# A change to a kernel

A Trainium2 kernel in Tile for eight cores. Each change is traced through the code before it is run; then its result is given, and at the end why.

## The inputs

From the reference program:

~~~python
D_MODEL = 1024
BATCH = 1
SEQ = 1024
DEPTH = 1
GRID_W = 64
CTX_LEN = 256
MIX_WIDTH = D_MODEL
POOL_WIDTH = MIX_WIDTH // 2
N_POOL_GROUPS = 4
POOL_GROUP_DIM = POOL_WIDTH // N_POOL_GROUPS
POOL_WINDOWS = (2, 4, 8, 16)
ATTN_WIDTH = MIX_WIDTH - POOL_WIDTH
N_HEADS = 8
HEAD_DIM = ATTN_WIDTH // N_HEADS
NA_KH = 8
NA_KW = 16
NA_QB = 16
NA_KB = 32
NA_NCB = GRID_W // NA_QB
D_FF = 4 * D_MODEL
N_MOD = 6
EPS = 1e-6
kernel_name = 'hybrid_pool_natten_dit_block'
_drawn_inputs = setup_float32
def setup_float32(seed: int = 0) -> dict:
    key = jax.random.key(0)
    ks = jax.random.split(key, 17)
    D = D_MODEL
    nrm = jax.random.normal
    return {
        'x': nrm(ks[0], (BATCH, SEQ, D), jnp.float32),
        'c': nrm(ks[1], (BATCH, D), jnp.float32),
        'ctx': nrm(ks[2], (BATCH, CTX_LEN, D), jnp.float32),
        'c_ctx': nrm(ks[3], (D,), jnp.float32),
        'w_mod': nrm(ks[4], (DEPTH, D, N_MOD * D), jnp.float32) * (0.5 * D ** -0.5),
        'b_mod': nrm(ks[5], (DEPTH, N_MOD * D), jnp.float32) * 0.02,
        'g_pre_mix': 1.0 + 0.1 * nrm(ks[6], (DEPTH, D), jnp.float32),
        'g_post_mix': 1.0 + 0.1 * nrm(ks[7], (DEPTH, D), jnp.float32),
        'g_pre_mlp': 1.0 + 0.1 * nrm(ks[8], (DEPTH, D), jnp.float32),
        'g_post_mlp': 1.0 + 0.1 * nrm(ks[9], (DEPTH, D), jnp.float32),
        'w_in': nrm(ks[10], (DEPTH, D, POOL_WIDTH + 3 * ATTN_WIDTH), jnp.float32) * D ** -0.5,
        'pool_w': nrm(ks[11], (DEPTH, N_POOL_GROUPS, POOL_GROUP_DIM, POOL_GROUP_DIM), jnp.float32) * POOL_GROUP_DIM ** -0.5,
        'pool_scale': 1.0 + 0.1 * nrm(ks[12], (DEPTH, POOL_WIDTH), jnp.float32),
        'rpb': 0.1 * nrm(ks[13], (DEPTH, N_HEADS, 2 * NA_KH - 1, 2 * NA_KW - 1), jnp.float32),
        'w_out': nrm(ks[14], (DEPTH, MIX_WIDTH, D), jnp.float32) * MIX_WIDTH ** -0.5,
        'w_mlp_in': nrm(ks[15], (DEPTH, D, D_FF), jnp.float32) * D ** -0.5,
        'w_mlp_out': nrm(ks[16], (DEPTH, D_FF, D), jnp.float32) * D_FF ** -0.5,
    }
def setup_float32(seed=0):
    import zlib
    import numpy as np
    out = dict(_drawn_inputs(seed))
    spreads = {}
    factors = {'rpb': 8.0}
    for name, (base, spread) in spreads.items():
        noise = np.random.default_rng([zlib.crc32(name.encode()), seed]).standard_normal(out[name].shape)
        drawn = base * np.exp(spread * noise) if base else spread * noise
        out[name] = __import__('jax').numpy.asarray(drawn.astype(out[name].dtype))
    for name, factor in factors.items():
        out[name] = (out[name] * factor).astype(out[name].dtype)
    return out
def setup_inputs():
    return {k: jnp.asarray(v).astype(jnp.bfloat16) for k, v in setup_float32(0).items()}
~~~

## The kernel

This version passes the check below.

~~~python
from concourse import mybir, bass
from concourse.replica_groups import get_cc_xor_peer_info
import numpy as np
import ml_dtypes
from contextlib import ExitStack
BF = mybir.dt.bfloat16
F32 = mybir.dt.float32
AF = mybir.ActivationFunctionType
OP = mybir.AluOpType
AX = mybir.AxisListType
BFNP = ml_dtypes.bfloat16
G8 = [list(range(8))]
NEG = -1.0e30
DBG = False
def input_shard_spec():
    return {
        "w_mlp_in": (None, None, "hbm"),
        "w_mlp_out": (None, "hbm", None),
        "rpb": (None, ("core_a", "core_b", "hbm"), None, None),
        "ctx": (None, ("core_a", "core_b", "hbm"), None),
    }
def _mask_tables():
    tok = np.arange(1024)
    row, col = tok // 64, tok % 64
    qh = np.zeros((64, 1024), np.float32)
    km = np.zeros((64, 1024), np.float32)
    for r in range(16):
        qh[r] = row == r
        rs = min(max(r - 4, 0), 8)
        km[r] = np.where((row >= rs) & (row < rs + 8), 0.0, NEG)
    grp = [0, 1, 2, 0]
    for n in range(4):
        kc0 = min(max(16 * n - 8, 0), 32)
        for qc in range(16):
            i = 16 + grp[n] * 16 + qc
            qg = 16 * n + qc
            qs = min(max(qg - 8, 0), 48)
            qh[i] += (col == qg)
            inblk = (col >= kc0) & (col < kc0 + 32)
            ok = (col >= qs) & (col < qs + 16)
            km[i] = np.where(inblk, np.where(ok, 0.0, NEG), km[i])
    qh = qh.reshape(64, 2, 8, 4, 16).transpose(0, 1, 3, 4, 2).reshape(64, 1024)
    return np.stack([qh, km]).astype(BFNP)
def _pool_tables():
    out = np.zeros((4, 128, 400), np.float32)
    for g, w in enumerate((2, 4, 8, 16)):
        lo = w // 2
        hi = w - 1 - lo
        B = np.zeros((1024, 1024), np.float32)
        for t in range(1024):
            s, e = max(t - lo, 0), min(t + hi + 1, 1024)
            B[s:e, t] = 1.0 / (e - s)
            B[t, t] -= 1.0
        out[g, :, 0:128] = B[0:128, 0:128]
        out[g, :, 128:256] = B[128:256, 128:256]
        out[g, :, 256:384] = B[896:1024, 896:1024]
        out[g, :, 384:392] = B[0:128, 128:136]
        out[g, :, 392:400] = B[256:384, 248:256]
    return out.astype(BFNP)
def kernel(tc, ins, outs):
    nc = tc.nc
    out = outs[0]
    V, S, P, T, SY = nc.vector, nc.scalar, nc.gpsimd, nc.tensor, nc.sync
    x, win, wmod = ins["x"], ins["w_in"], ins["w_mod"]
    pid = nc.partition_id()
    mask_d = nc.inline_tensor(_mask_tables(), name="mask_d")
    pool_d = nc.inline_tensor(_pool_tables(), name="pool_d")
    id_d = nc.inline_tensor(np.eye(128).astype(BFNP), name="id_d")
    def dbg(name, ap, dt=BF):
        if DBG:
            shp = [int(s) for s in ap.shape]
            d = nc.dram_tensor("dbg_" + name, shp, dt)
            SY.dma_start(out=d.ap() if hasattr(d, "ap") else d[tuple(slice(None) for _ in shp)], in_=ap)
    with tc.sbuf_pool(name="sb", bufs=1) as sb, tc.sbuf_pool(name="wk", bufs=3) as wk, ExitStack() as late_ps:
        ps1 = ExitStack()
        order = ExitStack()
        order.enter_context(tc.manual_schedule(engines={mybir.EngineType.PE, mybir.EngineType.DVE, mybir.EngineType.Activation}))
        pbig = ps1.enter_context(tc.psum_pool(name="pbig", bufs=2))
        psm = ps1.enter_context(tc.psum_pool(name="psm", bufs=4))
        def big(name):
            return pbig.tile([128, 2, 512], F32, name=name, tag="big")
        def sm(shape, dt, name):
            return psm.tile(shape, dt, name=name, tag="sm")
        def gated(i, g):
            if g is not None:
                tc.add_manual_dep(i.ins, g.ins.name, mybir.DependencyInfo(mybir.DependencyClass.Sync, mybir.DependencyReason.DATA), reason="order of the loads")
        ident = sb.tile([128, 128], BF, name="ident")
        crow = sb.tile([16, 128], BF, name="crow")
        xown = sb.tile([128, 1024], BF, name="xown")
        S.dma_start(out=crow[0:8, :], in_=ins["c"].rearrange("o (a p) -> (o a) p", p=128))
        SY.dma_start(out=xown[:], in_=x[0].rearrange("(q r t) d -> r q t d", q=4, r=8, t=32)[bass.ds(pid, 1)])
        S.dma_start(out=crow[8:16, :], in_=ins["c_ctx"].rearrange("(a p) -> a p", p=128))
        S.dma_start(out=ident[:], in_=id_d[:, :])
        wm1 = sb.tile([128, 8, 256], BF, name="wm1")
        SY.dma_start(out=wm1[:], in_=wmod[0, :, bass.ds(pid * 256, 256)].rearrange("(k p) n -> p k n", p=128))
        cown = sb.tile([32, 1024], BF, name="cown")
        SY.dma_start(out=cown[:], in_=ins["ctx"][0])
        vrow = sb.tile([84, 128], BF, name="vrow")
        SY.dma_start(out=vrow[0:48, :], in_=ins["b_mod"].rearrange("o (a p) -> (o a) p", p=128))
        SY.dma_start(out=vrow[48:56, :], in_=ins["g_pre_mix"].rearrange("o (a p) -> (o a) p", p=128))
        Esb = sb.tile([23, 64], BF, name="Esb")
        V.memset(Esb[:], 0.0)
        SY.dma_start(out=Esb[4:19, 16:47], in_=ins["rpb"][0, 0])
        wi = sb.tile([128, 8, 256], BF, name="wi")
        for i, base in enumerate((512, 0, 1024, 1536)):
            SY.dma_start(out=wi[:, :, 64 * i:64 * i + 64],
                         in_=win[0, :, bass.ds(pid * 64 + base, 64)].rearrange("(k p) n -> p k n", p=128))
        Ed = nc.dram_tensor("Ed", [23, 64], BF)
        Td = nc.dram_tensor("Td", [48, 736], BF)
        SY.dma_start(out=Ed[:, :], in_=Esb[:])
        for i, nm in enumerate(("g_post_mix", "g_pre_mlp", "g_post_mlp")):
            SY.dma_start(out=vrow[56 + 8 * i:64 + 8 * i, :], in_=ins[nm].rearrange("o (a p) -> (o a) p", p=128))
        SY.dma_start(out=vrow[80:84, :], in_=ins["pool_scale"].rearrange("o (a p) -> (o a) p", p=128))
        nhalf = sb.tile([128, 1], F32, name="nhalf")
        P.memset(nhalf[:], -0.5)
        epsb = sb.tile([128, 1], F32, name="epsb")
        P.memset(epsb[:], 1e-6)
        warm = sb.tile([128, 1], F32, name="warm")
        S.activation(warm[:], epsb[:], AF.Exp)
        kTc = sb.tile([128, 256], BF, name="kTc")
        P.memset(kTc[64:128, :], 0.0)
        def rstd_of(ss, n, name):
            b_ = sb.tile([n, 2], F32, name=name + "_b")
            V.tensor_scalar(b_[:, 0:1], ss[:, 0:1], 1.0 / 1024, 1e-6, OP.mult, OP.add)
            V.scalar_tensor_tensor(b_[:, 1:2], ss[:, 1:2], 1.0 / 1024, b_[:, 0:1], OP.mult, OP.add)
            rs = sb.tile([n, 1], F32, name=name + "_rs")
            P.tensor_tensor(rs[:], b_[:, 1:2], nhalf[0:n, :], OP.pow)
            return rs
        def sumsq(src, n, name):
            ss = sb.tile([n, 2], F32, name=name + "_ss")
            jk = sb.tile([128, 2, 512], BF, name=name + "_jk", tag="jk")
            S.activation(jk[0:n, 0, :], src[:, 0:512], AF.Square, accum_out=ss[:, 0:1])
            V.scalar_tensor_tensor(jk[0:n, 1, :], src[:, 512:1024], 1.0, src[:, 512:1024], OP.mult, OP.mult, accum_out=ss[:, 1:2])
            return ss
        hot = sb.tile([128, 512], BF, name="hot", tag="yr")
        V.memset(hot[:], 1.0)
        phot = big("phot")
        def heat(n):
            for _ in range(n):
                T.matmul(phot[:, 0, :], lhsT=hot[:, 0:128], rhs=hot[:], start=True, stop=True)
        heat(5)
        pt = sm([128, 16], BF, "p_sil")
        T.transpose(pt[:], crow[:], ident[0:16, 0:16])
        heat(5)
        cf = sb.tile([128, 16], F32, name="cf")
        V.tensor_copy(cf[:], pt[:])
        cneg = sb.tile([128, 16], F32, name="cneg")
        V.tensor_scalar(cneg[:], cf[:], -1.0, 80.0, OP.mult, OP.min)
        cex = sb.tile([128, 16], F32, name="cex")
        S.activation(cex[:], cneg[:], AF.Exp)
        xss = sumsq(xown, 128, "nx")
        rx = rstd_of(xss, 128, "nx")
        V.tensor_scalar(cex[:], cex[:], 1.0, None, OP.add)
        V.reciprocal(cex[:], cex[:])
        sT = sb.tile([128, 2, 8], BF, name="sT")
        V.tensor_tensor(sT[:].rearrange("p a b -> p (a b)"), cex[:], cf[:], OP.mult)
        m1 = sb.tile([128, 4], F32, name="m1")
        m1all = sb.tile([128, 8, 4], F32, name="m1all")
        pm1 = sm([128, 2, 2], F32, "p_m1")
        for j in range(2):
            for k in range(8):
                T.matmul(pm1[:, j, :], lhsT=wm1[:, k, 128 * j:128 * j + 128], rhs=sT[:, :, k], start=(k == 0), stop=(k == 7))
        S.activation(m1[:], pm1[:].rearrange("p a b -> p (a b)"), AF.Copy)
        xn = sb.tile([128, 1024], BF, name="xn", tag="xa")
        V.tensor_scalar(xn[:], xown[:], rx[:, 0:1], None, OP.mult)
        xs = sb.tile([128, 4, 8, 32], BF, name="xs")
        for hf in range(2):
            p = sm([128, 8, 64], BF, "p_x")
            for k in range(8):
                T.transpose(p[:, k, :], xn[64 * hf:64 * hf + 64, 128 * k:128 * k + 128], ident[64 * hf:64 * hf + 64, 64 * hf:64 * hf + 64])
            for s_ in range(2):
                if hf == 0:
                    V.tensor_copy(xs[:, s_, :, :], p[:, :, 32 * s_:32 * s_ + 32])
                else:
                    gx = S.activation(xs[:, 2 + s_, :, :], p[:, :, 32 * s_:32 * s_ + 32], AF.Copy)
        vec = sb.tile([128, 84], F32, name="vec")
        pv = sm([128, 56], BF, "p_v")
        T.transpose(pv[:], vrow[0:56, :], ident[0:56, 0:56])
        V.tensor_copy(vec[:, 0:56], pv[:])
        heat(12)
        css = sumsq(cown, 32, "nc")
        rc = rstd_of(css, 32, "nc")
        xT = sb.tile([128, 4, 8, 8, 32], BF, name="xT", tag="xg")
        cT = sb.tile([128, 8, 8, 32], BF, name="cT")
        cs = sb.tile([128, 8, 32], BF, name="cs")
        qT = sb.tile([128, 1024], BF, name="qT")
        kT = sb.tile([128, 1024], BF, name="kT")
        for t, o in enumerate((15, 7, -1)):
            SY.dma_start(
                out=bass.AP(Td[:, :].tensor, t * 16 * 736, [[32, 23], [736, 16], [1, 32]]),
                in_=bass.AP(Ed[:, :].tensor, 16 + o, [[64, 23], [-1, 16], [1, 32]]))
        gated(SY.dma_start(out=qT[64:128, :], in_=mask_d[0, :, :]), gx)
        gated(SY.dma_start(out=kT[64:128, :], in_=mask_d[1, :, :]), gx)
        bias = sb.tile([128, 2, 3, 384], BF, name="bias")
        for a in range(2):
            for t in range(3):
                SY.dma_start(out=bias[:, a, t, :],
                             in_=bass.AP(Td[:, :].tensor, t * 16 * 736 + (11, 7)[a] * 32,
                                         [[736, 16], [-32, 8], [1, 384]]))
        ptab = sb.tile([128, 400], BF, name="ptab")
        with tc.collective(replica_groups=G8, shared_outs=[m1all[:], xT[:, 0], xT[:, 1], xT[:, 2], xT[:, 3], cT[:]], sems=6) as cc:
            cc.remote_dma_broadcast_einops(m1all[:], m1[:], remote_sem=cc.sems[0], repeat="R p f -> S p R f")
            for q in range(4):
                cc.remote_dma_broadcast_einops(xT[:, q].rearrange("p r k t -> p r (k t)"), xs[:, q].rearrange("p k t -> p (k t)"),
                                               remote_sem=cc.sems[1 + q], repeat="R p f -> S p R f")
            cc.wait_inc(cc.sems[0], 16, acquire=[m1all[:]])
            mm = sb.tile([128, 16, 2], F32, name="mm")
            V.tensor_tensor(mm[:], m1all[:].rearrange("p r (j v) -> p (r j) v", v=2),
                            vec[:, 0:16].rearrange("p (a o) -> p a o", o=1).to_broadcast([128, 16, 2]), OP.add)
            av = sb.tile([128, 8, 2], F32, name="av")
            V.scalar_tensor_tensor(av[:], mm[:, 8:16, :], 1.0,
                                   vec[:, 48:56].rearrange("p (a o) -> p a o", o=1).to_broadcast([128, 8, 2]), OP.add, OP.mult)
            wa = sb.tile([128, 8, 256], BF, name="wa")
            wc = sb.tile([128, 8, 128], BF, name="wc")
            for k in range(8):
                if k % 3 == 2:
                    S.activation(wa[:, k, :], wi[:, k, :], AF.Copy, scale=av[:, k, 0:1])
                else:
                    V.tensor_scalar(wa[:, k, :], wi[:, k, :], av[:, k, 0:1], None, OP.mult)
                if k == 0:
                    shb = sb.tile([128, 8, 2], BF, name="shb")
                    V.tensor_copy(shb[:], mm[:, 0:8, :])
            cn = sb.tile([32, 1024], BF, name="cn")
            V.tensor_scalar(cn[:], cown[:], rc[:, 0:1], None, OP.mult)
            psh = sm([128, 3], F32, "p_sh")
            for c_, (lo, vv) in enumerate(((0, 0), (128, 0), (128, 1))):
                for k in range(8):
                    T.matmul(psh[:, c_:c_ + 1], lhsT=wi[:, k, lo:lo + 128], rhs=shb[:, k, vv:vv + 1], start=(k == 0), stop=(k == 7))
            shf = sb.tile([128, 3], F32, name="shf")
            V.tensor_copy(shf[:], psh[:])
            for k in range(8):
                if k % 2:
                    S.activation(wc[:, k, :], wi[:, k, 128:256], AF.Copy, scale=av[:, k, 1:2])
                else:
                    P.tensor_scalar(wc[:, k, :], wi[:, k, 128:256], av[:, k, 1:2], None, OP.mult)
            for q in range(4):
                cc.wait_inc(cc.sems[1 + q], 16, acquire=[xT[:, q]])
            uT = sb.tile([128, 1024], BF, name="uT")
            vn = sb.tile([128, 4, 16, 32], BF, name="vn")
            VU = sb.tile([128, 4, 6, 64], BF, name="VU")
            Vc = sb.tile([128, 2, 64], BF, name="Vc")
            vTc = sb.tile([128, 256], BF, name="vTc")
            pps = {}
            def projB(q):
                pB = sm([128, 256], F32, "projB")
                for k in range(8):
                    T.matmul(pB[:], lhsT=wa[:, k, 128:256], rhs=xT[:, q, :, k, :], start=(k == 0), stop=(k == 7))
                S.activation(kT[0:64, 256 * q:256 * q + 256], pB[0:64, :], AF.Identity, bias=shf[0:64, 1:2])
                pv_ = pB[64:128, :]
                S.activation(vn[64:128, 0::3, 4 * q:4 * q + 4, :], pv_.rearrange("p (r n c) -> p n r c", n=2, c=32), AF.Identity, bias=shf[64:128, 1:2])
                for n in (1, 2):
                    S.activation(vn[64:128, n, 4 * q:4 * q + 4, :], pv_.rearrange("p (r c) -> p r c", c=64)[:, :, 16 * n - 8:16 * n + 24],
                                 AF.Identity, bias=shf[64:128, 1:2])
            def projA(q):
                pA = sm([128, 256], F32, "projA")
                for k in range(8):
                    T.matmul(pA[:], lhsT=wa[:, k, 0:128], rhs=xT[:, q, :, k, :], start=(k == 0), stop=(k == 7))
                V.tensor_scalar(qT[0:64, :].rearrange("p (a c r) -> p a r c", a=2, r=8)[:, q // 2, 4 * (q % 2):4 * (q % 2) + 4, :],
                                pA[0:64, :].rearrange("p (r c) -> p r c", c=64), shf[0:64, 0:1], 0.125, OP.add, OP.mult)
                V.tensor_scalar(uT[64:128, 256 * q:256 * q + 256], pA[64:128, :], shf[64:128, 0:1], None, OP.add)
            def trans(q):
                p = sm([128, 6, 64], BF, "p_vu")
                for n in range(4):
                    T.transpose(p[:, n, :], vn[64:128, n, 4 * q:4 * q + 4, :].rearrange("p a b -> p (a b)"), ident[64:128, 64:128])
                for b in range(2):
                    T.transpose(p[:, 4 + b, :], uT[64:128, 256 * q + 128 * b:256 * q + 128 * b + 128], ident[64:128, 64:128])
                V.tensor_copy(VU[:, q], p[:])
            projB(0)
            projA(0)
            p = sm([128, 8, 32], BF, "p_cx")
            for k in range(8):
                T.transpose(p[:, k, :], cn[:, 128 * k:128 * k + 128], ident[0:32, 0:32])
            V.tensor_copy(cs[:], p[:])
            cc.remote_dma_broadcast_einops(cT[:].rearrange("p r k t -> p r (k t)"), cs[:].rearrange("p k t -> p (k t)"),
                                           remote_sem=cc.sems[5], repeat="R p f -> S p R f")
            cc.wait_inc(cc.sems[5], 16, acquire=[cT[:]])
            projB(1)
            projA(1)
            trans(0)
            projB(2)
            projA(2)
            trans(1)
        gated(SY.dma_start(out=ptab[:], in_=pool_d[bass.ds(pid // 2, 1), :, :].rearrange("a p n -> p (a n)")), gx)
        wm2 = sb.tile([128, 8, 512], BF, name="wm2", tag="wa8")
        for k in range(4):
            gated(SY.dma_start(out=wm2[:, 2 * k:2 * k + 2, :],
                               in_=wmod[0, 256 * k:256 * k + 256, bass.ds(pid * 512 + 2048, 512)].rearrange("(k p) n -> p k n", p=128)), gx)
        pw = sb.tile([64, 8, 128], BF, name="pw")
        gated(SY.dma_start(out=pw[:], in_=ins["pool_w"][0].rearrange("g (h c) d -> c (g h) d", h=2)), gx)
        wo = sb.tile([128, 8, 1024], BF, name="wo")
        for k in range(4):
            gated(SY.dma_start(out=wo[:, 2 * k:2 * k + 2, :], in_=ins["w_out"][0, 256 * k:256 * k + 256, :].rearrange("(k p) n -> p k n", p=128)), gx)
        xres = sb.tile([128, 1024], BF, name="xres")
        xv = x[0].rearrange("(a r n q) d -> a n q r d", a=2, r=8, n=4, q=16)
        gated(SY.dma_start(out=xres[:], in_=xv[bass.ds(pid // 4, 1), bass.ds(pid % 4, 1)]), gx)
        pc = sm([128, 256], F32, "p_c")
        for k in range(8):
            T.matmul(pc[:], lhsT=wc[:, k, :], rhs=cT[:, :, k, :], start=(k == 0), stop=(k == 7))
        S.activation(kTc[0:64, :], pc[0:64, :], AF.Identity, bias=shf[0:64, 2:3])
        S.activation(vTc[64:128, :], pc[64:128, :], AF.Identity, bias=shf[64:128, 2:3])
        trans(2)
        def ctxV():
            p = sm([128, 2, 64], BF, "p_vc")
            T.transpose(p[:, 0, :], vTc[64:128, 64:192], ident[64:128, 64:128])
            T.transpose(p[0:64, 1, :], vTc[64:128, 0:64], ident[64:128, 64:128])
            T.transpose(p[64:128, 1, :], vTc[64:128, 192:256], ident[64:128, 64:128])
            V.tensor_copy(Vc[:], p[:])
        send = sb.tile([64, 8, 128], BF, name="send")
        dsend = sb.tile([64, 8, 128], BF, name="dsend")
        def pool_d_(a):
            p = sm([64, 512], F32, "p_d")
            ub = lambda b: VU[:, b // 2, 4 + b % 2, :]
            for bl in range(4):
                b = 4 * a + bl
                t0 = 0 if b == 0 else (256 if b == 7 else 128)
                T.matmul(p[:, 128 * bl:128 * bl + 128], lhsT=ub(b), rhs=ptab[:, t0:t0 + 128], start=True, stop=False)
                if b > 0:
                    T.matmul(p[:, 128 * bl:128 * bl + 8], lhsT=ub(b - 1), rhs=ptab[:, 384:392], start=False, stop=(b == 7))
                if b < 7:
                    T.matmul(p[:, 128 * bl + 120:128 * bl + 128], lhsT=ub(b + 1), rhs=ptab[:, 392:400], start=False, stop=True)
            return V.tensor_copy(dsend[:, 4 * a:4 * a + 4, :].rearrange("p n (q r) -> p n q r", r=8),
                                 p[:].rearrange("p (r n q) -> p n q r", r=8, n=4))
        drecv = sb.tile([64, 8, 128], BF, name="drecv")
        recv = sb.tile([64, 8, 128], BF, name="recv")
        m2 = sb.tile([128, 4], F32, name="m2")
        m2all = sb.tile([128, 8, 4], F32, name="m2all")
        mv = sb.tile([128, 32], F32, name="mv")
        gg = sb.tile([128, 3, 8], BF, name="gg")
        GG = sb.tile([128, 3, 1024], BF, name="GG")
        Gd = nc.dram_tensor("Gd", [24, 128], BF)
        def mod2():
            pv2 = sm([128, 84], BF, "p_v2")
            T.transpose(pv2[:], vrow[:], ident[0:84, 0:84])
            V.tensor_copy(vec[:, 56:84], pv2[:, 56:84])
            pm2 = sm([128, 4], F32, "p_m2")
            for j in range(4):
                for k in range(8):
                    T.matmul(pm2[:, j:j + 1], lhsT=wm2[:, k, 128 * j:128 * j + 128], rhs=sT[:, 0, k:k + 1], start=(k == 0), stop=(k == 7))
            V.tensor_copy(m2[:], pm2[:])
        def exchange1():
            with tc.collective(replica_groups=G8, shared_outs=[m2all[:]], sems=1) as cc:
                cc.remote_dma_broadcast_einops(m2all[:], m2[:], remote_sem=cc.sems[0], repeat="R p f -> S p R f")
                cc.wait_inc(cc.sems[0], 16, acquire=[m2all[:]])
        def exchange2():
            with tc.collective(replica_groups=G8, shared_outs=[drecv[:]], sems=1) as cc:
                cc.remote_dma_broadcast_einops(drecv[:], dsend[:], remote_sem=cc.sems[0], rearrange="R p S f -> S p R f")
                cc.wait_inc(cc.sems[0], 16, acquire=[drecv[:]])
        def loadG(i, g=None):
            gated(SY.dma_start(out=GG[:, i, :], in_=bass.AP(Gd[:, :].tensor, 1024 * i, [[0, 128], [1, 1024]])), g)
        def gains():
            V.tensor_tensor(mv[:], m2all[:].rearrange("p r j -> p (r j)"), vec[:, 16:48], OP.add)
            V.tensor_tensor(gg[:, 0, :], mv[:, 0:8], vec[:, 56:64], OP.mult)
            V.scalar_tensor_tensor(gg[:, 1, :], mv[:, 16:24], 1.0, vec[:, 64:72], OP.add, OP.mult)
            V.tensor_tensor(gg[:, 2, :], mv[:, 24:32], vec[:, 72:80], OP.mult)
            pg = sm([24, 128], BF, "p_gg")
            T.transpose(pg[:], gg[:].rearrange("p a b -> p (a b)"), ident[:])
            grow = sb.tile([24, 128], BF, name="grow")
            V.tensor_copy(grow[:], pg[:])
            SY.dma_start(out=Gd[:, :], in_=grow[:])
            for i in range(2):
                loadG(i)
        gat = sb.tile([128, 8, 2, 512], BF, name="gat", tag="xg")
        for j in range(8):
            P.memset(gat[:, j, :], 0.0)
        W1 = sb.tile([128, 8, 8, 256], BF, name="W1")
        W2 = sb.tile([128, 16, 1024], BF, name="W2")
        def loadW1(c_, g):
            gated(SY.dma_start(out=W1[:, c_], in_=ins["w_mlp_in"][0, :, 256 * c_:256 * c_ + 256].rearrange("(k p) n -> p k n", p=128)), g)
        def loadW2(k, g):
            gated(SY.dma_start(out=W2[:, 2 * k:2 * k + 2, :],
                               in_=ins["w_mlp_out"][0, 256 * k:256 * k + 256, :].rearrange("(k p) n -> p k n", p=128)), g)
        qv = qT[:].rearrange("p (a n t) -> p a n t", a=2, n=4)
        kv = kT[:].rearrange("p (r c) -> p r c", c=64)
        KC0 = (0, 8, 24, 32)
        SC, PR, SU, RI, PTP, PO, OB = {}, {}, {}, {}, {}, {}, {}
        def qk(j):
            a, n = j // 4, j % 4
            t = (0, 1, 1, 2)[n]
            k0 = 4 * a
            lq = qv[:, a, n]
            sc = SC[j] = big("sc")
            kk = lambda r0, r1: kv[:, k0 + r0:k0 + r1, KC0[n]:KC0[n] + 32]
            T.matmul(sc[:, 0, 0:256], lhsT=lq, rhs=kk(0, 8), start=True, stop=False)
            T.matmul(sc[:, 0, 0:256], lhsT=ident[:], rhs=bias[:, a, t, 0:256], start=False, stop=True)
            T.matmul(sc[:, 0, 256:320], lhsT=lq, rhs=kTc[:, 0:64], start=True, stop=True)
            T.matmul(sc[:, 1, 0:128], lhsT=lq, rhs=kk(8, 12), start=True, stop=False)
            T.matmul(sc[:, 1, 0:128], lhsT=ident[:], rhs=bias[:, a, t, 256:384], start=False, stop=True)
            T.matmul(sc[:, 1, 128:320], lhsT=lq, rhs=kTc[:, 64:256], start=True, stop=True)
            if j >= 2:
                for i in range(2):
                    T.matmul(sc[:, i, 320:512], lhsT=ident[:], rhs=qT[:, 0:192], start=True, stop=True)
        def soft(j):
            mx = wk.tile([128, 1], F32, name="mx", tag="mx")
            V.tensor_reduce(mx[:], SC[j][:, :, 0:320], AX.XY, OP.max, negate=True)
            pr = PR[j] = wk.tile([128, 2, 320], BF, name="pr", tag="pr")
            su = SU[j] = wk.tile([128, 1], F32, name="su", tag="su")
            return S.activation(pr[:], SC[j][:, :, 0:320], AF.Exp, bias=mx[:, 0:1], accum_out=su[:, 0:1])
        def ptr(j):
            pr = PR[j]
            ptp = PTP[j] = sm([128, 5, 128], BF, "ptp")
            T.transpose(ptp[:, 0, :], pr[:, 0, 0:128], ident[:])
            T.transpose(ptp[:, 1, :], pr[:, 0, 128:256], ident[:])
            T.transpose(ptp[:, 2, :], pr[:, 1, 0:128], ident[:])
            T.transpose(ptp[:, 3, :], pr[:, 1, 128:256], ident[:])
            T.transpose(ptp[0:64, 4, :], pr[:, 0, 256:320], ident[:])
            T.transpose(ptp[64:128, 4, :], pr[:, 1, 256:320], ident[:])
        def pvm(j):
            a, n = j // 4, j % 4
            pT = wk.tile([128, 5, 128], BF, name="pT", tag="pT")
            V.tensor_copy(pT[:], PTP[j][:])
            po = PO[j] = sm([128, 64], F32, "p_o")
            vch = [VU[:, a, n, :], VU[:, a + 1, n, :], VU[:, a + 2, n, :], Vc[:, 0, :], Vc[:, 1, :]]
            for i in range(5):
                T.matmul(po[:], lhsT=pT[:, i, :], rhs=vch[i], start=(i == 0), stop=(i == 4))
        def obm(j):
            ob = OB[j] = wk.tile([128, 64], BF, name="ob", tag="ob")
            S.activation(ob[:], PO[j][:], AF.Copy, scale=RI[j][:, 0:1])
        def otr(j):
            pot = sm([64, 128], F32, "p_ot")
            T.matmul(pot[:], lhsT=OB[j][:], rhs=ident[:], start=True, stop=True)
            return S.activation(send[:, j, :], pot[:], AF.Copy)
        def rec(j):
            ri = RI[j] = wk.tile([128, 1], F32, name="ri", tag="ri")
            V.reciprocal(ri[:], SU[j][:])
        mixT = sb.tile([128, 8, 128], BF, name="mixT")
        pmx = []
        def wo_pool(hf):
            for k in range(4):
                T.matmul(pmx[hf][:], lhsT=mixT[:, k, :], rhs=wo[:, k, 512 * hf:512 * hf + 512], start=(k == 0), stop=False)
        for j in range(10):
            if j < 8:
                qk(j)
            if j == 1:
                projB(3)
                ctxV()
            if j == 2:
                projA(3)
            if 1 <= j <= 8:
                ptr(j - 1)
            if j == 8:
                pmx.append(pbig.tile([128, 512], F32, name="pmx", tag="big"))
                wo_pool(0)
            if j >= 3:
                obm(j - 3)
            if 2 <= j <= 9:
                pvm(j - 2)
            if j < 8:
                gs = soft(j)
                if 2 <= j < 5:
                    loadW1(j - 2, gs)
            if 1 <= j <= 8:
                rec(j - 1)
            if j == 2:
                mod2()
            if j == 3:
                trans(3)
                pool_d_(0)
                exchange1()
            if j == 4:
                pool_d_(1)
                exchange2()
            if j >= 3:
                otr(j - 3)
            if j == 5:
                gains()
            if j == 7:
                py = sm([128, 4, 128], F32, "p_y")
                for g in range(4):
                    for h in range(2):
                        T.matmul(py[:, g, :], lhsT=pw[:, 2 * g + h, :], rhs=drecv[:, 2 * g + h, :], start=(h == 0), stop=(h == 1))
                for g in range(4):
                    S.activation(mixT[:, g, :], py[:, g, :], AF.Copy, scale=vec[:, 80 + g:81 + g])
        obm(7)
        gl = otr(7)
        pmx.append(pbig.tile([128, 512], F32, name="pmx", tag="big"))
        wo_pool(1)
        phot = sm([128, 512], F32, "phot2")
        for _ in range(4):
            T.matmul(phot[:], lhsT=ident[:], rhs=wo[:, 0, 0:512], start=True, stop=True)
        with tc.collective(replica_groups=G8, shared_outs=[recv[:]], sems=1) as cc:
            cc.remote_dma_broadcast_einops(recv[:], send[:], remote_sem=cc.sems[0], rearrange="R p S f -> S p R f")
            cc.wait_inc(cc.sems[0], 16, acquire=[recv[:]])
        rv2 = recv[:].rearrange("p (g h) t -> p h g t", h=2)
        V.tensor_copy(mixT[0:64, 4:8, :], rv2[:, 0])
        gate = V.tensor_copy(mixT[64:128, 4:8, :], rv2[:, 1])
        loadG(2, gate)
        for c_ in range(3, 6):
            loadW1(c_, gate)
        for hf in range(2):
            for k in range(4, 8):
                T.matmul(pmx[hf][:], lhsT=mixT[:, k, :], rhs=wo[:, k, 512 * hf:512 * hf + 512], start=False, stop=(k == 7))
        warm2 = sb.tile([128, 1], F32, name="warm2")
        tc.add_manual_dep(S.activation(warm2[:], nhalf[:], AF.Sqrt, scale=-1.0).ins, gl.ins.name,
                          mybir.DependencyInfo(mybir.DependencyClass.NoSync, mybir.DependencyReason.DATA), reason="table after the last exp")
        def sd_of(ssb, b_, name):
            sd = sb.tile([128, 1], F32, name=name + "_sd")
            S.activation(sd[:], ssb, AF.Sqrt, scale=1.0 / 1024, bias=b_[:, 0:1])
            return sd
        def b_of(ssa, name):
            b_ = sb.tile([128, 1], F32, name=name + "_b")
            V.tensor_scalar(b_[:], ssa, 1.0 / 1024, 1e-6, OP.mult, OP.add)
            return b_
        def recip(sd, name):
            rs = sb.tile([128, 1], F32, name=name + "_rs")
            V.reciprocal(rs[:], sd[:])
            return rs
        def post(ps, resid, Grow, dst, name):
            ss = sb.tile([128, 2], F32, name=name + "_ss")
            jk = sb.tile([128, 2, 512], BF, name=name + "_jk", tag="jk")
            yg = sb.tile([128, 2, 512], BF, name=name + "_yg", tag="t1")
            S.activation(jk[:, 0, :], ps[0][:], AF.Square, accum_out=ss[:, 0:1])
            V.tensor_tensor(yg[:, 0, :], ps[0][:], Grow[:, 0:512], OP.mult)
            b_ = b_of(ss[:, 0:1], name)
            S.activation(jk[:, 1, :], ps[1][:], AF.Square, accum_out=ss[:, 1:2])
            rs = recip(sd_of(ss[:, 1:2], b_, name), name)
            yr = sb.tile([128, 512], BF, name=name + "_yr", tag="yr")
            S.activation(yr[:], ps[1][:], AF.Copy, scale=rs[:, 0:1])
            V.scalar_tensor_tensor(dst[:, 0:512], yg[:, 0, :], rs[:, 0:1], resid[:, 0:512], OP.mult, OP.add)
            V.tensor_tensor(yg[:, 1, :], yr[:], Grow[:, 512:1024], OP.mult)
            return V.tensor_tensor(dst[:, 512:1024], yg[:, 1, :], resid[:, 512:1024], OP.add)
        x1 = sb.tile([128, 1024], BF, name="x1")
        h2 = sb.tile([128, 2, 8, 129], BF, name="h2")
        V.tensor_copy(h2[:, 0, :, 128], mv[:, 8:16])
        post(pmx, xres, GG[:, 0, :], x1, "pm")
        ss2 = sb.tile([128, 2], F32, name="n2_ss")
        jk2 = sb.tile([128, 2, 512], BF, name="n2_jk", tag="jk")
        S.activation(jk2[:, 0, :], x1[:, 0:512], AF.Square, accum_out=ss2[:, 0:1])
        xa = sb.tile([128, 1024], BF, name="xa", tag="xa")
        hn = sb.tile([128, 1024], BF, name="hn")
        P.tensor_tensor(xa[:, 512:1024], x1[:, 512:1024], GG[:, 1, 512:1024], OP.mult)
        V.scalar_tensor_tensor(jk2[:, 1, :], x1[:, 512:1024], 1.0, x1[:, 512:1024], OP.mult, OP.mult, accum_out=ss2[:, 1:2])
        b2 = b_of(ss2[:, 0:1], "n2")
        V.tensor_tensor(xa[:, 0:512], x1[:, 0:512], GG[:, 1, 0:512], OP.mult)
        r2 = recip(sd_of(ss2[:, 1:2], b2, "n2"), "n2")
        for hf in range(2):
            V.tensor_scalar(hn[:, 512 * hf:512 * hf + 512], xa[:, 512 * hf:512 * hf + 512], r2[:, 0:1], None, OP.mult)
        for hf in range(2):
            p = sm([128, 4, 128], BF, "p_h2")
            for k in range(4):
                T.transpose(p[:, k, :], hn[:, 512 * hf + 128 * k:512 * hf + 128 * k + 128], ident[:])
            if hf == 0:
                S.activation(h2[:, 0, 0:4, 0:128], p[:], AF.Copy)
            else:
                V.tensor_copy(h2[:, 0, 4:8, 0:128], p[:])
        order.close()
        ps1.close()
        pz = late_ps.enter_context(tc.psum_pool(name="pz", bufs=8, reuse_waits="tile"))
        def z(shape, dt, name):
            return pz.tile(shape, dt, name=name, tag="z")
        def pair(cc, dst, src, sem):
            for arm in tc.SwitchCoreId([mybir.EngineType.Pool], n=128):
                p = get_cc_xor_peer_info(arm.logical, 1)
                cc.remote_dma(dst, src, remote_sem=sem, pid=p.peer_pid, routing_id=p.peer_routing_id, dma_engine_mask=p.peer_dma_mask)
        ypr = sb.tile([128, 1024], BF, name="ypr")
        ysd = sb.tile([128, 1024], BF, name="ysd")
        fin = sb.tile([128, 2, 512], BF, name="fin")
        with tc.collective(replica_groups=G8, shared_outs=[h2[:, 1], ypr[:], gat[:]], sems=16) as cc:
            pair(cc, h2[:, 1].rearrange("p a b -> p (a b)"), h2[:, 0].rearrange("p a b -> p (a b)"), cc.sems[0])
            cc.wait_inc(cc.sems[0], 16, acquire=[h2[:, 1]])
            act = sb.tile([128, 16, 2, 128], BF, name="act", tag="wa8")
            NOWN = 4
            gtile = sb.tile([128, 1], BF, name="gtile")
            gw = V.tensor_copy(gtile[:], h2[:, 1, 0, 0:1])
            for c_ in range(6, 8):
                loadW1(c_, gw)
            for k in range(8):
                loadW2(k, gw)
            def mlp1(m, lo, hi):
                w = lambda k: W1[:, m // 2, k, 128 * (m % 2):128 * (m % 2) + 128]
                ph = z([128, 2, 129], F32, "p_h")
                for k in range(8):
                    T.matmul(ph[:, 0:hi - lo, :], lhsT=w(k), rhs=h2[:, lo:hi, k, :], start=(k == 0), stop=(k == 7))
                rl = wk.tile([128, 2, 128], BF, name="rl", tag="rl")
                sp = wk.tile([128, 1], F32, name="sp", tag="sp")
                V.tensor_copy(sp[:], ph[:, 0, 128:129])
                S.activation(rl[:, 0:hi - lo, :], ph[:, 0:hi - lo, 0:128], AF.Relu, bias=sp[:, 0:1])
                V.tensor_tensor(act[:, m, lo:hi, :], rl[:, 0:hi - lo, :], rl[:, 0:hi - lo, :], OP.mult)
            for m in range(NOWN):
                mlp1(m, 0, 1)
            for m in range(NOWN, 16):
                mlp1(m, 0, 2)
            for m in range(NOWN):
                mlp1(m, 1, 2)
            pq = [z([128, 512], F32, "mlp2") for _ in range(2)]
            for hf in range(2):
                for m in range(16):
                    T.matmul(pq[hf][:], lhsT=act[:, m, 1, :], rhs=W2[:, m, 512 * hf:512 * hf + 512], start=(m == 0), stop=(m == 15))
            V.tensor_copy(ysd[:, 0:512], pq[0][:])
            S.activation(ysd[:, 512:1024], pq[1][:], AF.Copy)
            pair(cc, ypr[:], ysd[:], cc.sems[1])
            cc.wait_inc(cc.sems[1], 16, acquire=[ypr[:]])
            cols = ((0, 512), (512, 768), (768, 1024))
            py_ = [z([128, 512], F32, "mlp2o") for _ in cols]
            Gy = GG[:, 2, :]
            ssy = sb.tile([128, 3], F32, name="py_ss")
            jky = sb.tile([128, 2, 512], BF, name="py_jk", tag="jk")
            yg = sb.tile([128, 1024], BF, name="py_yg", tag="t1")
            bsum = sb.tile([128, 1], F32, name="py_b1")
            for i, (lo, hi) in enumerate(cols):
                pb = py_[i][:, 0:hi - lo]
                for m in range(16):
                    T.matmul(pb, lhsT=act[:, m, 0, :], rhs=W2[:, m, lo:hi], start=(m == 0), stop=(m == 15))
                    if m == 13:
                        T.matmul(pb, lhsT=ident[:], rhs=ypr[:, lo:hi], start=False, stop=False)
                S.activation(jky[:, 0, 0:hi - lo], pb, AF.Square, accum_out=ssy[:, i:i + 1])
                if i < 2:
                    V.tensor_tensor(yg[:, lo:hi], pb, Gy[:, lo:hi], OP.mult)
                if i == 1:
                    b0 = b_of(ssy[:, 0:1], "py")
                    V.scalar_tensor_tensor(bsum[:], ssy[:, 1:2], 1.0 / 1024, b0[:], OP.mult, OP.add)
            rs = recip(sd_of(ssy[:, 2:3], bsum, "py"), "py")
            yr = sb.tile([128, 512], BF, name="py_yr", tag="yr")
            S.activation(yr[:, 0:256], yg[:, 512:768], AF.Copy, scale=rs[:, 0:1])
            S.activation(yr[:, 256:512], py_[2][:, 0:256], AF.Copy, scale=rs[:, 0:1])
            V.scalar_tensor_tensor(fin[:, 0, :], yg[:, 0:512], rs[:, 0:1], x1[:, 0:512], OP.mult, OP.add)
            V.tensor_tensor(fin[:, 1, 0:256], yr[:, 0:256], x1[:, 512:768], OP.add)
            V.tensor_tensor(yg[:, 768:1024], yr[:, 256:512], Gy[:, 768:1024], OP.mult)
            V.tensor_tensor(fin[:, 1, 256:512], yg[:, 768:1024], x1[:, 768:1024], OP.add)
            for arm in tc.SwitchCoreId([mybir.EngineType.Pool], n=128):
                r = arm.logical % 8
                if r == 0:
                    for q in range(1, 8):
                        rr = get_cc_xor_peer_info(arm.logical - r + q, q)
                        for h in range(2):
                            cc.wait_inc(cc.sems[2 * q + h], bin(rr.peer_dma_mask).count("1"), acquire=[gat[:, q, h, :]])
                else:
                    p = get_cc_xor_peer_info(arm.logical, r)
                    for h in range(2):
                        cc.remote_dma(gat[:, r, h, :], fin[:, h, :], remote_sem=cc.sems[2 * r + h], pid=p.peer_pid, routing_id=p.peer_routing_id, dma_engine_mask=p.peer_dma_mask)
        ov = out[0].rearrange("(a r n q) d -> a n q r d", a=2, r=8, n=4, q=16)
        for j in range(8):
            src = fin[:] if j == 0 else gat[:, j]
            SY.dma_start(out=ov[j // 4, j % 4], in_=src.rearrange("p h f -> p (h f)"))
~~~

## The check

Each version is built for the chip and then run in the instruction-level simulator with its race detector on. The run must end, and the outputs must be finite and agree with the reference within bounds. A version can fail by a data race, a semaphore race, a deadlock, NaN or inf, wrong values, a read of memory that it has not written, or a refusal by the build. The simulator fills memory that was never written with NaN and refuses most reads of bytes that still belong to an earlier tile. Tile gives a tile its slot at its first write; tiles of one tag take their slots in the order in which the code first writes them, while other ready work may be reordered; a deadlock over slots is found when the kernel is built.

## Change 1, to the kernel above

~~~diff
--- before.py
+++ after.py
@@ -337,14 +337,12 @@
                 for k in range(8):
                     T.matmul(pm2[:, j:j + 1], lhsT=wm2[:, k, 128 * j:128 * j + 128], rhs=sT[:, 0, k:k + 1], start=(k == 0), stop=(k == 7))
             V.tensor_copy(m2[:], pm2[:])
-        def exchange1():
-            with tc.collective(replica_groups=G8, shared_outs=[m2all[:]], sems=1) as cc:
+        def exchange():
+            with tc.collective(replica_groups=G8, shared_outs=[m2all[:], drecv[:]], sems=2) as cc:
                 cc.remote_dma_broadcast_einops(m2all[:], m2[:], remote_sem=cc.sems[0], repeat="R p f -> S p R f")
+                cc.remote_dma_broadcast_einops(drecv[:], dsend[:], remote_sem=cc.sems[1], rearrange="R p S f -> S p R f")
                 cc.wait_inc(cc.sems[0], 16, acquire=[m2all[:]])
-        def exchange2():
-            with tc.collective(replica_groups=G8, shared_outs=[drecv[:]], sems=1) as cc:
-                cc.remote_dma_broadcast_einops(drecv[:], dsend[:], remote_sem=cc.sems[0], rearrange="R p S f -> S p R f")
-                cc.wait_inc(cc.sems[0], 16, acquire=[drecv[:]])
+                cc.wait_inc(cc.sems[1], 16, acquire=[drecv[:]])
         def loadG(i, g=None):
             gated(SY.dma_start(out=GG[:, i, :], in_=bass.AP(Gd[:, :].tensor, 1024 * i, [[0, 128], [1, 1024]])), g)
         def gains():
@@ -372,7 +370,8 @@
         qv = qT[:].rearrange("p (a n t) -> p a n t", a=2, n=4)
         kv = kT[:].rearrange("p (r c) -> p r c", c=64)
         KC0 = (0, 8, 24, 32)
-        SC, PR, SU, RI, PTP, PO, OB = {}, {}, {}, {}, {}, {}, {}
+        MX = {}
+        SC, PR, SU, RI, PTP, PO, OB, PT = {}, {}, {}, {}, {}, {}, {}, {}
         def qk(j):
             a, n = j // 4, j % 4
             t = (0, 1, 1, 2)[n]
@@ -387,11 +386,12 @@
             T.matmul(sc[:, 1, 0:128], lhsT=ident[:], rhs=bias[:, a, t, 256:384], start=False, stop=True)
             T.matmul(sc[:, 1, 128:320], lhsT=lq, rhs=kTc[:, 64:256], start=True, stop=True)
             if j >= 2:
-                for i in range(2):
-                    T.matmul(sc[:, i, 320:512], lhsT=ident[:], rhs=qT[:, 0:192], start=True, stop=True)
+                T.matmul(sc[:, 1, 320:512], lhsT=ident[:], rhs=qT[:, 0:192], start=True, stop=True)
+        def maxm(j):
+            mx = MX[j] = wk.tile([128, 1], F32, name="mx", tag="mx")
+            V.tensor_reduce(mx[:], SC[j][:, :, 0:320], AX.XY, OP.max, negate=True)
         def soft(j):
-            mx = wk.tile([128, 1], F32, name="mx", tag="mx")
-            V.tensor_reduce(mx[:], SC[j][:, :, 0:320], AX.XY, OP.max, negate=True)
+            mx = MX[j]
             pr = PR[j] = wk.tile([128, 2, 320], BF, name="pr", tag="pr")
             su = SU[j] = wk.tile([128, 1], F32, name="su", tag="su")
             return S.activation(pr[:], SC[j][:, :, 0:320], AF.Exp, bias=mx[:, 0:1], accum_out=su[:, 0:1])
@@ -406,12 +406,14 @@
             T.transpose(ptp[64:128, 4, :], pr[:, 1, 256:320], ident[:])
         def pvm(j):
             a, n = j // 4, j % 4
-            pT = wk.tile([128, 5, 128], BF, name="pT", tag="pT")
-            V.tensor_copy(pT[:], PTP[j][:])
+            pT = PT[j]
             po = PO[j] = sm([128, 64], F32, "p_o")
             vch = [VU[:, a, n, :], VU[:, a + 1, n, :], VU[:, a + 2, n, :], Vc[:, 0, :], Vc[:, 1, :]]
             for i in range(5):
                 T.matmul(po[:], lhsT=pT[:, i, :], rhs=vch[i], start=(i == 0), stop=(i == 4))
+        def ptc(j):
+            pT = PT[j] = wk.tile([128, 5, 128], BF, name="pT", tag="pT")
+            V.tensor_copy(pT[:], PTP[j][:])
         def obm(j):
             ob = OB[j] = wk.tile([128, 64], BF, name="ob", tag="ob")
             S.activation(ob[:], PO[j][:], AF.Copy, scale=RI[j][:, 0:1])
@@ -424,56 +426,62 @@
             V.reciprocal(ri[:], SU[j][:])
         mixT = sb.tile([128, 8, 128], BF, name="mixT")
         pmx = []
-        def wo_pool(hf):
-            for k in range(4):
+        def wo_pool(hf, k0, k1):
+            if k0 == 0:
+                pmx.append(pbig.tile([128, 512], F32, name="pmx", tag="big"))
+            for k in range(k0, k1):
                 T.matmul(pmx[hf][:], lhsT=mixT[:, k, :], rhs=wo[:, k, 512 * hf:512 * hf + 512], start=(k == 0), stop=False)
-        for j in range(10):
-            if j < 8:
-                qk(j)
+        for j in range(8):
+            qk(j)
+            maxm(j)
+            if j >= 3:
+                otr(j - 3)
+            if j >= 2:
+                pvm(j - 2)
+                obm(j - 2)
             if j == 1:
+                ctxV()
                 projB(3)
-                ctxV()
-            if j == 2:
-                projA(3)
-            if 1 <= j <= 8:
-                ptr(j - 1)
-            if j == 8:
-                pmx.append(pbig.tile([128, 512], F32, name="pmx", tag="big"))
-                wo_pool(0)
-            if j >= 3:
-                obm(j - 3)
-            if 2 <= j <= 9:
-                pvm(j - 2)
-            if j < 8:
-                gs = soft(j)
-                if 2 <= j < 5:
-                    loadW1(j - 2, gs)
-            if 1 <= j <= 8:
-                rec(j - 1)
-            if j == 2:
-                mod2()
             if j == 3:
                 trans(3)
-                pool_d_(0)
-                exchange1()
+                mod2()
             if j == 4:
                 pool_d_(1)
-                exchange2()
-            if j >= 3:
-                otr(j - 3)
-            if j == 5:
-                gains()
+                exchange()
             if j == 7:
                 py = sm([128, 4, 128], F32, "p_y")
                 for g in range(4):
                     for h in range(2):
                         T.matmul(py[:, g, :], lhsT=pw[:, 2 * g + h, :], rhs=drecv[:, 2 * g + h, :], start=(h == 0), stop=(h == 1))
-                for g in range(4):
-                    S.activation(mixT[:, g, :], py[:, g, :], AF.Copy, scale=vec[:, 80 + g:81 + g])
+            if j >= 1:
+                ptr(j - 1)
+                rec(j - 1)
+                ptc(j - 1)
+            if j == 2:
+                projA(3)
+                pool_d_(0)
+            if j == 6:
+                gains()
+            gs = soft(j)
+            if 2 <= j < 5:
+                loadW1(j - 2, gs)
+        for g in range(2):
+            V.tensor_scalar(mixT[:, g, :], py[:, g, :], vec[:, 80 + g:81 + g], None, OP.mult)
+        for g in range(2, 4):
+            S.activation(mixT[:, g, :], py[:, g, :], AF.Copy, scale=vec[:, 80 + g:81 + g])
+        otr(5)
+        pvm(6)
+        obm(6)
+        ptr(7)
+        rec(7)
+        ptc(7)
+        otr(6)
+        wo_pool(0, 0, 2)
+        pvm(7)
         obm(7)
+        wo_pool(0, 2, 4)
         gl = otr(7)
-        pmx.append(pbig.tile([128, 512], F32, name="pmx", tag="big"))
-        wo_pool(1)
+        wo_pool(1, 0, 4)
         phot = sm([128, 512], F32, "phot2")
         for _ in range(4):
             T.matmul(phot[:], lhsT=ident[:], rhs=wo[:, 0, 0:512], start=True, stop=True)
~~~

### Trace

1. The diff, hunk by hunk.
 - `exchange1` and `exchange2` become one `exchange` with `sems=2` and shared outputs `m2all` and `drecv`.
 - New dictionaries `MX` and `PT` are added.
 - `qk` writes its filler columns 320:512 in bank 1 only.
 - The max moves out of `soft` into `maxm`, tag `mx`.
 - The PSUM copy moves out of `pvm` into `ptc`, tag `pT`.
 - `wo_pool` takes a k range and allocates `pmx` itself.
 - The loop over `j` runs 8 trips in a new order, with the tail unrolled. Half of the `mixT` pool copies move to `V`.

2. Exchange. Does either broadcast read bytes not yet written? `m2` is written by `mod2()` at j=3. `dsend[:, 0:4]` comes from `pool_d_(0)` at j=2 and `dsend[:, 4:8]` from `pool_d_(1)` at j=4, just before `exchange()`. Both receive buffers are in `shared_outs`. `cc.sems[0]` and `cc.sems[1]` each get one broadcast and one wait for 16, so neither wait can be met by the other's increments. Readers: `gains()` at j=6 reads `m2all`, and the `py` matmuls at j=7 read `drecv`, both after the acquires. The waits of the removed blocks travel with the new one.

3. Can the exchange hang across cores? Its inputs need PE, DVE and ACT work up to j=4. None of that work reads `m2all` or `drecv`; the first such read is at j=6. The `gat` memsets on `P` need the `xg` slot that `xT` holds, and the last readers of `xT` are `projB(3)` at j=1 and `projA(3)` at j=2. Neither uses Pool, so that slot is freed independently of the exchange. No cycle appears.

4. Filler. Does dropping `sc[:, 0, 320:512]` expose unwritten PSUM? `maxm` and `soft` read `SC[j][:, :, 0:320]`. Bank 0 gets 0:256 and 256:320; bank 1 gets 0:128 and 128:320. All 320 columns of each bank are written. The remaining filler has `start=True`, which the Trainium skill's PSUM page says clears bits and not data; the groups of that bank are finished by then. The filler reads `qT[:, 0:192]`, rows 0:64 from `projA(0)` and `projA(1)`, rows 64:128 from the mask DMA.

5. Names, first trips.
 - j=0: `qk(0)`, `maxm(0)` sets MX[0], `soft(0)` sets PR[0] and SU[0].
 - j=1: `qk`, `maxm`, `ctxV`, `projB(3)`; `ptr(0)` uses PR[0], `rec(0)` uses SU[0], `ptc(0)` uses PTP[0]; then `soft(1)`.
 - j=2: `pvm(0)` uses PT[0] and `Vc` (written at j=1); `obm(0)` uses PO[0] and RI[0]; `ptr(1)`, `rec(1)`, `ptc(1)`; `projA(3)`, `pool_d_(0)`, `soft(2)`.
 - j=3: `otr(0)` uses OB[0] from j=2.
 Every key exists before its lookup.

6. Middle and last trips.
 - j=6: `otr(3)` after `obm(3)` at j=5; `pvm(4)` after `ptc(4)` at j=5.
 - j=7: `otr(4)`, `pvm(5)`, `obm(5)`, `ptr(6)`, `rec(6)`, `ptc(6)`, `soft(7)`.
 - Tail: `otr(5)`, `pvm(6)`, `obm(6)`, `ptr(7)`, `rec(7)`, `ptc(7)`, `otr(6)`, `pvm(7)`, `obm(7)`, `otr(7)`.
 Each of the functions covers j = 0 to 7 exactly once, so `send` is complete.

7. Is projected data ready for the moved readers? `qk(4)` needs `kT` token rows 4 to 15 and `qT` with a=1; `projB(3)` ran at j=1 and `projA(3)` at j=2. `pool_d_(0)` at j=2 precedes `trans(3)`, which looks risky. Its blocks are b=0..3, with neighbours up to `ub(4)`, that is `VU[:, 2, 4, :]`, written by `trans(2)` before the loop. `pool_d_(1)` reaches `VU[:, 3]`, written by `trans(3)` at j=3. `pvm(4)` at j=6 reads `VU[:, 3, ...]` only for a+2=3, also after j=3. The suspicion falls at `ub(b + 1)` with b=3.

8. Slots of `wk`, three per tag. `pr`, `su`, `pT`, `ob` and `ri` are written in one trip and last read in the next; `mx` lives inside its trip. At most two tiles of a tag are live, so a third write waits on nothing later in the order.

9. Tag `big`, two slots of two banks. `sc(2)` needs the slot of `sc(0)`, whose last reader `soft(0)` precedes it. `pmx[0]` is first written in `wo_pool(0, 0, 2)`, after `soft(6)`; `pmx[1]` in `wo_pool(1, 0, 4)`, after `soft(7)`. Allocation happens only when k0 is 0, so `pmx` has exactly two entries. `pmx[0]` has `start` at k=0 only; from there until k 4:8 accumulate, PE's other writes (`po`, `p_ot`, `pmx[1]`, `phot2`) go to other banks, so its bits survive.

10. Tag `sm`, four slots. The order at j=3 is p_ot(0), p_o(1), p_vu, p_v2, p_m2, ptp(2); each is read directly after it is written. The longest-lived is `py` at j=7: `ptp(6)` follows and is read by `ptc(6)`, then `py` is read before `otr(5)` writes another tile. With PE, DVE and ACT in code order, every release a new tile needs lies earlier in that order. No slot cycle is found.

11. The `mixT` split. `V.tensor_scalar` reads `py`, F32 in PSUM, with a [128,1] F32 scalar from SBUF, and writes bf16 in SBUF: one PSUM tensor input, legal. Could DVE and ACT collide, since `py` is exactly 512 F32, one bank? The PSUM page warns that even read against read collides. Tile, however, serializes same-bank accesses of two engines within one tensor, and `py` is one tile, so the collision is ordered away. `vec[:, 80:84]` was written in `mod2()` at j=3. `wo_pool(0, 0, 2)` reads chunks 0 and 1 from `V`, and 2:4 reads those from `S`; all are written earlier.

12. Remaining places. `gains()` at j=6 reads `vec[:, 56:80]` (j=3) and writes `mv`, `gg` and `Gd`; each `GG` load finishes before its own readers by data dependence. `loadW1` 0 to 2 still gate on `soft(2..4)`, and `gl` is still the last `send` write, after the last Exp. The `gat` memsets and W2 loads are untouched. SBUF does not grow: the tags and shapes are the same.

13. Weighing. No fault remains after the trace. The riskiest new access is the shared read of the `py` bank by DVE and ACT, closed by `py` being one tile whose same-bank accesses Tile orders. Next is `pool_d_(0)` before `trans(3)`, closed by `ub(4)` belonging to q=2. What is left open is only how the builder treats two different broadcasts in one collective, which the separate `cc.sems` cover. The forecast is a pass.

Verdict before the run: it passes the check (chance of passing: 88 in 100).

### Result

The version passed the check.

## Why change 1 passed

A near version produced NaN or inf:

~~~text
concourse.bass_interp.WorkerFailure: Worker process crashed during simulation: 1 (exit code 1), 2 (exit code 1), 3 (exit code 1), 4 (exit code 1), 5 (exit code 1), 6 (exit code 1), 8 (exit code 1)
Worker 1 raised bass_rust.NonfiniteError: p_vu_569 has 16384 nan elements, 33.33333333333333%
(The other workers' errors are in this exception's `raised`, and on stderr.)
~~~

From that version to this one:

~~~diff
--- before.py
+++ after.py
@@ -443,7 +443,6 @@
                 ctxV()
                 projB(3)
-            if j == 2:
+            if j == 3:
                 trans(3)
-            if j == 3:
                 mod2()
             if j == 4:
@@ -461,5 +460,4 @@
             if j == 2:
                 projA(3)
-            if j == 3:
                 pool_d_(0)
             if j == 6:
~~~

The easiest break was the input of `trans(3)`. It transposes `uT[64:128, 256 * q + 128 * b:...]`, and for q=3 the only writer of those columns is `projA(3)`. Change 1 puts `projA(3)` late in trip 2, after `ptc(j - 1)`, while `trans(3)` stands early in its trip. The line that keeps it right is `if j == 3:` over `trans(3)`: trip 3 comes after all of trip 2.

The near version had `if j == 2:` there, so `trans(3)` came before `projA(3)` in code order. A read with no earlier write has no dependence on the later one, so it took bytes still holding the simulator's NaN fill.

The message fits. `p_vu` has six 64-column blocks: four from `vn`, already written by `projB(3)` at j=1, and two from `uT`. Two of six is 33.33%, and 128 × 2 × 64 = 16384. The message does not name `uT`; the count and the order of the calls leave it as the only source.

The rule comes from the code and the check's statement that unwritten memory is NaN. The kernel before the change kept `projA(3)` at j=2 and `trans(3)` at j=3.

VU's later readers also follow: `pool_d_(1)` at j=4 and `pvm(4)` at j=6. `pool_d_(0)` reaches no further than `ub(4)`, written by `trans(2)`.

The trace in hindsight. Steps 5 to 7 decide it: they place `projA(3)` at j=2 and `trans(3)` at j=3 and check the readers of `VU`. The link that the near run shows to be fragile, `uT` from `projA(3)` into `trans(3)`, is never stated; step 7 tests the readers of `VU` rather than what `trans(3)` itself reads, and step 13 does not list it among the risks. The pass settles for the simulator step 13's open doubt, that a `repeat=` and a `rearrange=` broadcast with separate `cc.sems` may share one collective (the first collective of the kernel before the change already held six `repeat=` ones), and finds no slot cycle or `py` conflict. It settles nothing about the chip.

To carry over. When a change reorders calls inside an unrolled loop, check for each moved call who writes every buffer it reads, including the order of two calls within one trip; here `trans(3)` must follow `projA(3)`.
